# A change to a kernel

A Trainium2 kernel in raw Bass. Each change is traced through the code before it is run; then its result is given, and at the end why.

## The inputs

From the reference program:

~~~python
D_MODEL = 1024
BATCH = 1
SEQ = 256
DEPTH = 1
DEC_BATCH = 1
DEC_SEQ = 1024
PAST_LEN = 128
SSD_D_INNER = 1024
SSD_HEAD_DIM = 64
SSD_N_HEADS = SSD_D_INNER // SSD_HEAD_DIM
SSD_N_GROUPS = 2
SSD_D_STATE = 64
SSD_CONV = 5
SSD_CHUNK = 128
SSD_CONV_DIM = SSD_D_INNER + 2 * SSD_N_GROUPS * SSD_D_STATE
ATTN_HEADS = 8
ATTN_HEAD_DIM = 64
ATTN_V_DIM = 2 * ATTN_HEAD_DIM
ATTN_QK_WIDTH = ATTN_HEADS * 2 * ATTN_HEAD_DIM
ATTN_V_WIDTH = ATTN_HEADS * ATTN_V_DIM
Q_BLOCK = 128
REL_BUCKETS = 32
REL_MAX_DIST = 128
PEER_N_KEYS = 128
PEER_N_EXPERTS = PEER_N_KEYS * PEER_N_KEYS
PEER_HEADS = 8
PEER_D_KEY = 128
PEER_TOPK = 16
PEER_TOKEN_BLOCK = 128
IN_WIDTH = SSD_D_INNER + SSD_CONV_DIM + 2 * SSD_N_HEADS + 2 * ATTN_QK_WIDTH + ATTN_V_WIDTH + 2 * D_MODEL
EPS = 1e-6
kernel_name = "hybrid_ssd_diffattn_peer_encoder"
~~~

The reference program's inputs, by name, type and shape:

~~~text
x_prompt: float32 [1, 256, 1024]
x_sample: float32 [1, 1024, 1024]
rel_bias: float32 [32, 8]
norm1_gain: float32 [1, 1024]
w_in: float32 [1, 1024, 7456]
conv_w: float32 [1, 5, 1, 1280]
conv_b: float32 [1, 1280]
dt_bias_f: float32 [1, 16]
dt_bias_b: float32 [1, 16]
a_log_f: float32 [1, 16]
a_log_b: float32 [1, 16]
d_skip: float32 [1, 16]
ssd_norm_gain: float32 [1, 1024]
w_ssd_proj: float32 [1, 1024, 1024]
q_norm_gain: float32 [1, 64]
k_norm_gain: float32 [1, 64]
lambda_q1: float32 [1, 64]
lambda_k1: float32 [1, 64]
lambda_q2: float32 [1, 64]
lambda_k2: float32 [1, 64]
subln_gain: float32 [1, 128]
w_attn_proj: float32 [1, 1024, 1024]
w_out: float32 [1, 1024, 1024]
norm2_gain: float32 [1, 1024]
peer_w_q: float32 [1, 1024, 1024]
peer_sub_keys: float32 [1, 2, 128, 64]
peer_u: float32 [1, 16384, 1024]
peer_v: float32 [1, 16384, 1024]
~~~

## The kernel

This version passes the check below. Parts that the changes do not touch are left out, as marked.

~~~python
import math
from contextlib import ExitStack
import concourse.bass as bass
from concourse import mybir
F32 = mybir.dt.float32
U32 = mybir.dt.uint32
ALU = mybir.AluOpType
ACT = mybir.ActivationFunctionType
AX = mybir.AxisListType
P = 128
D = 1024
DC = D // P
PROMPT, SAMPLE = 256, 1024
T = PROMPT + SAMPLE
# ... lines 15 to 22 left out
ROW_Z, ROW_XBC, ROW_Q, ROW_K, ROW_GS, ROW_GA = 0, 1024, 2304, 3328, 4352, 5376
PROJ_TILES = 50
KEYS, TOPK, PHEADS = 128, 16, 8
REL, REL_MAX = 32, 128
GB = 4
GT = GB * P
TD = T - GT
DB = TD // P
# ... lines 31 to 35 left out
    def __init__(self, eng, sem, base=0):
        self.eng, self.sem, self.n = eng, sem, base
# ... lines 38 to 45 left out
class Consts:
# ... lines 47 to 51 left out
    def software_semaphore(self, name):
        return self.nc.alloc_semaphore(name=name)
# ... lines 54 to 75 left out
def project(nc, c, x, gain1, w_feat, w_v, conv_w, conv_b, vec32, feat, v_tok, dt_steps):
    with ExitStack() as ctx:
        sb = lambda n, s, d=F32: ctx.enter_context(nc.sbuf_tensor(n, s, d))
        sem = c.semaphore
        FR = mybir.dt.float32r
        PASSES = ((0, 0), (0, 1), (1, 0))
        opening = sb("opening", [P, 2 * (PADW + CONVW)])
        x_in = [opening[:, b * D:(b + 1) * D] for b in range(2)]
# ... lines 84 to 104 left out
        xt_done, x_hi = sem("p_xt_done"), sem("p_x_hi")
        x_lo = [sem(f"p_x_lo{q}") for q in range(2)]
# ... lines 107 to 132 left out
        with nc.Block() as block:
# ... lines 134 to 169 left out
            def _(act):
                def part_hi(piece, b, loads, dst, wide=D):
                    act.wait_ge(raw_in[b], 16 * loads)
                    nc.scalar.activation(dst, raw[b][:, 0:wide], ACT.Copy).then_inc(w_hi, 1)
                def x_part_hi(n):
                    for q in range(2):
                        act.wait_ge(xt_done, 2 * n + q + 1)
                        nc.scalar.activation(xn[0][:, 4 * q:4 * q + 4, n * P:(n + 1) * P], xt[q][:], ACT.Copy).then_inc(x_hi, 1)
                def square(n):
# ... lines 179 to 184 left out
                    nc.scalar.activation(x_sq, x_in[b][:], ACT.Square, accum_out=ms[:, b:b + 1]).then_inc(sq_done, 1)
# ... lines 186 to 257 left out
                for j in range(VB):
# ... lines 259 to 261 left out
                    nc.scalar.activation(thirds(out[0]), acc[0][:, :, 0:VN], ACT.Copy).then_inc(evacuated[0], 1)
# ... lines 263 to 276 left out
            def _(dve):
                dve.wait_ge(g1_in, 16)
                def scale_turned(n):
                    for q in range(2):
                        dve.wait_ge(x_turned, n * 2 + q + 1)
                        if n:
                            dve.wait_ge(x_lo[q], n)
                        nc.vector.tensor_tensor(xt[q][:], turned[q][:], g1[:, 4 * q:4 * q + 4].unsqueeze(2).broadcast_to([P, 4, P]),
                                                ALU.mult).then_inc(xt_done, 1)
                def x_part_lo(n):
                    at = (slice(None), slice(4, 8), slice(n * P, (n + 1) * P))
                    dve.wait_ge(x_hi, 2 * n + 2)
                    nc.vector.tensor_tensor(xn[1][at], xt[1][:], xn[0][at].bitcast(F32), ALU.subtract).then_inc(x_lo[1], 1)
                def mean(n):
                    b = n % 2
                    dve.wait_ge(sq_done, n + 1)
                    nc.vector.tensor_scalar(rt[:, b:b + 1], ms[:, b:b + 1], 1.0 / D, EPS, ALU.mult, ALU.add).then_inc(ms_done, 1)
                mean(0)
                for n in range(TB):
# ... lines 296 to 303 left out
                    nc.vector.tensor_scalar(x_nrm[b][:], x_in[b][:], ms[:, b:b + 1], None, ALU.mult).then_inc(x_scaled, 1)
# ... lines 305 to 360 left out
            def _(pe):
                def tile_part(s, b, half):
# ... lines 363 to 365 left out
                    if b == 0 and half == 0:
                        for q in range(2):
                            pe.wait_ge(x_lo[q], (t0 + tn) // P)
# ... lines 369 to 402 left out
                for tb in range(TB):
                    b = tb % 2
                    pe.wait_ge(evacuated[b], V0 + tb // 2)
                    for k in range(DC):
                        for i, (p, q) in enumerate(PASSES):
                            x_part = xn[p][:, k, tb * P:(tb + 1) * P]
# ... lines 409 to 415 left out
            def _(pool):
                def part_lo(piece, b, hi, lo, wide=D):
                    pool.wait_ge(w_hi, piece + 1)
                    nc.gpsimd.tensor_tensor(lo, raw[b][:, 0:wide], hi.bitcast(F32), ALU.subtract).then_inc(w_lo, 1)
                def x_part_lo(n):
                    at = (slice(None), slice(0, 4), slice(n * P, (n + 1) * P))
                    pool.wait_ge(x_hi, 2 * n + 1)
                    nc.gpsimd.tensor_tensor(xn[1][at], xt[0][:], xn[0][at].bitcast(F32), ALU.subtract).then_inc(x_lo[0], 1)
# ... lines 424 to 430 left out
                pool.wait_ge(x_lo[1], TB)
# ... lines 432 to 460 left out
                for tb in range(TB):
                    b = tb % 2
                    pool.wait_ge(evacuated[b], V0 + tb // 2 + 1)
                    pool.dma_start(v_tok[tb * P:(tb + 1) * P, :], out[b][:, 0:D]).then_inc(stored[b], 16)
# ... lines 465 to 470 left out
def ssd(nc, c, feat, dt_steps, d_col, gain, yn_feat, rpart):
# ... lines 472 to 488 left out
    FR = mybir.dt.float32r
    with ExitStack() as ctx:
        sb = lambda n, s, d=F32: ctx.enter_context(nc.sbuf_tensor(n, s, d))
        ps = lambda n, s: ctx.enter_context(nc.psum_tensor(n, s, F32))
        sem = c.semaphore
# ... lines 494 to 515 left out
        after, before, zero = (t[:, 0:P] for t in (xw[0][0], xw[0][1], xw[1][0]))
# ... lines 517 to 527 left out
        py = [ps(f"py{b}", [P, 512]) for b in range(2)]
# ... lines 529 to 537 left out
        first = [seg[:, j, :] for j in range(4)] + [t[:] for t in turn_bank]
# ... lines 539 to 549 left out
        x_in, z_in = [sem(f"s_x_in{j}") for j in range(3)], sem("s_z_in")
# ... lines 551 to 564 left out
        with nc.Block() as block:
            @block.sync
            def _(sp):
                sp.dma_start(steps3[:], dt_steps).then_inc(steps_in, 16)
                def load_x(q):
                    for j in range(2):
                        row = ROW_XBC + (2 * q + j) * P
                        sp.dma_start(xT[q % 3][j][:], feat[row:row + P, :]).then_inc(x_in[q % 3], 16)
                def load_z(q):
                    for j in range(2):
                        row = ROW_Z + (2 * q + j) * P
                        sp.dma_start(zT[j][:], feat[row:row + P, :]).then_inc(z_in, 16)
# ... lines 577 to 670 left out
            def _(act):
                def keep_turned(q, u):
                    act.wait_ge(x_turned, q * UNITS + u + 1)
                    bank = turn_bank[u % 2] if q == 0 else turn_bank[0]
                    nc.scalar.activation(x_tok[q % 2][:, 2 * u:2 * u + 2, :].rearrange("p a b -> p (a b)"), bank[:],
                                         ACT.Copy).then_inc(x_tok_done, 1)
# ... lines 677 to 685 left out
                for k in range(2 * TB):
                    act.wait_ge(pe_a, TB + 6 + k + 1)
                    nc.scalar.activation(cbT[:, k // TB, k % TB, :], py[k % 2][:, 0:P], ACT.Copy).then_inc(act_a, 1)
# ... lines 689 to 702 left out
                nc.scalar.activation(rows[:], seg[:], ACT.Copy).then_inc(row_hi, 1)
                def keep_y(n):
                    q, ch = divmod(n, TB)
                    act.wait_ge(y_done, n + 1)
                    nc.scalar.activation(y_all[:, 2 * q:2 * q + 2, ch * P:(ch + 1) * P],
                                         py[n % 2][:, 0:2 * P].rearrange("p (a b) -> p a b", a=2), ACT.Copy).then_inc(y_read, 1)
# ... lines 709 to 750 left out
                nc.scalar.activation(rpart[0][0:ROWS, :], rinv, ACT.Copy).then_inc(qk_hi, 1)
            @block.tensor
            def _(pe):
# ... lines 754 to 776 left out
                pe.wait_ge(x_in[0], 32)
# ... lines 778 to 811 left out
                def cumulate(n):
# ... lines 813 to 816 left out
                    for d in range(2):
# ... lines 818 to 822 left out
                        nc.tensor.matmul(ring[at % 3].rearrange("p (a b) -> p a b", a=4), ident_r[:],
                                         neg[d][:].unsqueeze(1).broadcast_to([P, 4, P]), start=False, stop=True).then_inc(masked, 1)
# ... lines 825 to 846 left out
                for n in range(2, LAST + 3):
                    if n < LAST:
                        cumulate(n)
                    for qn, u in ahead(TURNS_AT, n):
                        if qn < QUADS:
                            pe.wait_ge(x_in[qn % 3], 32 * (qn // 3 + 1))
# ... lines 853 to 892 left out
            def _(dve):
# ... lines 894 to 959 left out
                nc.vector.tensor_tensor(rows[64:P], seg[64:P], rows[64:P].bitcast(F32), ALU.subtract).then_inc(row_lo, 1)
# ... lines 961 to 1004 left out
def attention(nc, c, feat, v_tok, rel_bias, bucket_hot, q_gain, k_gain, lam_vecs, sub_gain, rpart, o_feat):
# ... lines 1006 to 1029 left out
    with ExitStack() as ctx:
        sb = lambda n, s, d=F32: ctx.enter_context(nc.sbuf_tensor(n, s, d))
        ps = lambda n, s: ctx.enter_context(nc.psum_tensor(n, s, F32))
        sem = c.semaphore
# ... lines 1034 to 1040 left out
        FR = mybir.dt.float32r
# ... lines 1042 to 1085 left out
        with nc.Block() as block:
            @block.sync
            def _(sp):
                for dst, src in ((rel[:], rel_bias), (hot, bucket_hot)):
                    sp.dma_start(dst, src).then_inc(tab_in, 16)
                def load_small():
                    for dst, src in ((qg[:], q_gain), (kg[:], k_gain), (sg_[:], sub_gain)):
                        sp.dma_start(dst, src).then_inc(small_in, 16)
                    sp.dma_start(lamv[:], lam_vecs.unsqueeze(0).broadcast_to([P, 4, HD])).then_inc(small_in, 16)
                for h in range(HEADS):
                    if h:
                        sp.wait_ge(spread_read, 6 * h)
                    for j, row in enumerate((ROW_Q, ROW_K)):
                        sp.dma_start(raw[j][:], feat[bass.ds(row + h * P, P), :]).then_inc(k_in, 16)
# ... lines 1100 to 1163 left out
            def _(act):
# ... lines 1165 to 1167 left out
                nc.scalar.activation(rtab_sb, scf[0:HEADS, :], ACT.Copy).then_inc(tab_copied, 1)
                def turn_copy(n, h):
                    for u, k, nk in uses[n]:
# ... lines 1171 to 1174 left out
                        nc.scalar.activation(wT[g][:, k:k + nk, col:col + P], tr[u % 2][:, 0:nk, :],
                                             ACT.Copy).then_inc(tr_read[u % 2], 1)
                def keep_output(g, h):
                    q0, qn = groups[g][0], groups[g][1]
                    act.wait_ge(pv_done[g], h + 1)
                    nc.scalar.activation(o_all[:, bass.ds(h, 1), q0:q0 + qn].rearrange("p a t -> p (a t)"),
                                         po[PO[g]][:, 0:qn], ACT.Copy).then_inc(po_read[PO[g]], 1)
# ... lines 1182 to 1226 left out
                nc.scalar.activation(rpart[0][0:ROWS, :], rinv[0:ROWS, :], ACT.Copy).then_inc(rinv_hi, 1)
# ... lines 1228 to 1334 left out
            def _(dve):
# ... lines 1336 to 1344 left out
                def rest_of_rinv(n):
                    dve.wait_ge(rinv_hi, n)
                    nc.vector.tensor_tensor(rpart[1][0:ROWS, :], rinv[0:ROWS, :], rpart[0][0:ROWS, :].bitcast(F32), ALU.subtract).then_inc(rinv_lo, 1)
# ... lines 1348 to 1424 left out
def mix(nc, c, feat, yn_feat, o_feat, w_ssd, w_attn, w_out, wo, mixed):
    FR = mybir.dt.float32r
    PASSES = ((0, 0), (0, 1), (1, 0))
    NT = 2 * DC
    with ExitStack() as ctx:
        sb = lambda n, s, d=F32: ctx.enter_context(nc.sbuf_tensor(n, s, d))
        sem = c.semaphore
# ... lines 1432 to 1447 left out
        landed = lambda k: mixed[:, k, :] if k < DC else piece[k % 2][:]
        with nc.Block() as block:
            @block.sync
            def _(sp):
# ... lines 1452 to 1463 left out
                def load_gate(n):
# ... lines 1465 to 1468 left out
                    row = (ROW_GS, ROW_GA)[n // DC] + n % DC * P
                    sp.dma_start(gate[n % 2][:], feat[row:row + P, :]).then_inc(gate_in[n % 2], 16)
# ... lines 1471 to 1490 left out
            def _(pool):
                def part_lo(n):
                    pool.wait_ge(w_hi, n + 1)
                    b = n % 2
                    nc.gpsimd.tensor_tensor(whole(w[b][1]), raw[b][:], whole(w[b][0]).bitcast(F32), ALU.subtract).then_inc(w_lo, 1)
# ... lines 1496 to 1498 left out
            def _(act):
                def piece_hi(k):
# ... lines 1501 to 1505 left out
                    nc.scalar.activation(src[0][:, k % DC, :], landed(k), ACT.Copy).then_inc(src_hi, 1)
                def part_hi(n):
# ... lines 1508 to 1510 left out
                    nc.scalar.activation(whole(w[n % 2][0]), raw[n % 2][:], ACT.Copy).then_inc(w_hi, 1)
# ... lines 1512 to 1545 left out
            def _(dve):
                def piece_lo(k):
                    dve.wait_ge(src_hi, k + 1)
                    nc.vector.tensor_tensor(src[1][:, k % DC, :], landed(k), src[0][:, k % DC, :].bitcast(F32),
                                            ALU.subtract).then_inc(src_lo, 1)
# ... lines 1551 to 1566 left out
def route(nc, c, x, wo, gain2, xn, w_q, keys, h_tok, hn_tok, routed, xn2_feat, expert_tok, gate_tok):
# ... lines 1568 to 1571 left out
    with ExitStack() as ctx:
        sb = lambda n, s, d=F32: ctx.enter_context(nc.sbuf_tensor(n, s, d))
        ps = lambda n, s: ctx.enter_context(nc.psum_tensor(n, s, F32))
        sem = c.semaphore
# ... lines 1576 to 1591 left out
        gates = [sb(f"r_gate{b}", [P, PHEADS, TOPK]) for b in range(2)]
# ... lines 1593 to 1607 left out
        x_in = [sem(f"r_x_in{b}") for b in range(2)]
# ... lines 1609 to 1616 left out
        last_stored = c.software_semaphore("r_last_stored")
        shift_done, exp_done, turned, kept, stored = (sem(f"r_{n}") for n in ("shift_done", "exp_done", "turned", "kept", "stored"))
        with nc.Block() as block:
            @block.sync
            def _(sp):
                for b in range(2):
                    sp.dma_start(xb[b][:], x[b * P:(b + 1) * P, :]).then_inc(x_in[b], 16)
# ... lines 1624 to 1628 left out
                for n in range(TB):
                    b, at = n % 2, slice(n * P, (n + 1) * P)
                    sp.wait_ge(h_done, n + 1)
                    sp.dma_start(h_tok[at, :], xb[b][:]).then_inc(h_stored[b], 16)
                    sp.wait_ge(hn_done, n + 1)
                    if n < GB:
                        sp.dma_start(hn_tok[at, :], hn[b][:]).then_inc(hn_stored[b], 16)
                    if n + 2 < TB:
                        sp.wait_ge(h_stored[b], 16 * (n // 2 + 1))
                        sp.dma_start(xb[b][:], x[(n + 2) * P:(n + 3) * P, :]).then_inc(x_in[b], 16)
# ... lines 1639 to 1642 left out
                sp.dma_start(routed[:, :, 0:T - P], out[:, :, 0:T - P]).then_inc(stored, 16)
                sp.wait_ge(kept, TB)
                sp.dma_start(routed[:, :, T - P:], out[:, :, T - P:]).then_inc(last_stored, 16)
                sp.wait_ge(stored, 16 * (TB - GB + 1))
                for b in range(2):
                    sp.wait_ge(h_stored[b], 16 * (TB // 2))
                    sp.wait_ge(hn_stored[b], 16 * ((GB + 1 - b) // 2))
# ... lines 1650 to 1677 left out
            def _(act):
                act.wait_ge(eps_done, 1)
                act.wait_ge(g2_in, 16)
                def root(n):
# ... lines 1682 to 1689 left out
                    nc.scalar.activation(rt[:, b:b + 1], ms[:, b:b + 1], ACT.Sqrt, scale=1.0 / D, bias=eps[:, 0:1]).then_inc(rt_done, 1)
                def scale_rows(n):
# ... lines 1692 to 1697 left out
                    nc.scalar.activation(hn[b][:], xb[b][:], ACT.Copy, scale=ms[:, b:b + 1]).then_inc(hn_done, 1)
# ... lines 1699 to 1705 left out
                def keep_queries(n, half):
# ... lines 1707 to 1709 left out
                    nc.scalar.activation(qb[:, half * HQ:(half + 1) * HQ, :], pq[:], ACT.Copy).then_inc(q_copied, 1)
                def gates_of(n):
                    act.wait_ge(shift_done, n + 1)
                    nc.scalar.activation(gates[n % 2][:], gates[n % 2][:], ACT.Exp).then_inc(exp_done, 1)
                def keep_turned(n):
                    act.wait_ge(turned, n + 1)
                    nc.scalar.activation(out[:, :, n * P:(n + 1) * P], turn_ps[:, 0:3, :], ACT.Copy).then_inc(kept, 1)
# ... lines 1717 to 1818 left out
            def _(dve):
                dve.wait_ge(rank_done, 1)
                PER = 12
                def sum_rows(n):
                    b = n % 2
                    dve.wait_ge(h_sum, n + 1)
                    dve.wait_ge(x_in[b], 16 * (n // 2 + 1))
# ... lines 1826 to 1844 left out
                def block_of(n, more):
# ... lines 1846 to 1897 left out
                    if 1 <= n <= GB:
                        nc.vector.scalar_tensor_tensor(out=expert_tok[:, n - 1, :], in0=pick[1][:], scalar=float(KEYS), in1=pick[0][:],
# ... lines 1900 to 1902 left out
                    step(nc.vector.scalar_tensor_tensor(out=topf[:, 0:8, 1:TOPK], in0=topi[:, 0:8, 1:TOPK], scalar=1.0,
                                                        in1=topi[:, 0:8, 0:TOPK - 1], op0=ALU.mult, op1=ALU.subtract))
# ... lines 1905 to 1913 left out
                    nc.vector.tensor_tensor(gate[:], best[:], best[:, :, 0:1].broadcast_to([P, PHEADS, TOPK]),
                                            ALU.subtract).then_inc(shift_done, 1)
                    settle()
                    nc.vector.tensor_tensor(hit[0][:], begins[:].unsqueeze(1).broadcast_to([P, SLOTS, TOPK]),
                                            posf[0][:].unsqueeze(2).broadcast_to([P, SLOTS, TOPK]), ALU.is_le).then_inc(marked[0], 1)
# ... lines 1919 to 1927 left out
                    nc.vector.tensor_tensor(hit[1][:], rank[:].unsqueeze(1).broadcast_to([P, SLOTS, TOPK]),
                                            posf[1][:].unsqueeze(2).broadcast_to([P, SLOTS, TOPK]), ALU.is_equal).then_inc(marked[1], 1)
# ... lines 1930 to 1933 left out
                def fold_last(j):
# ... lines 1935 to 1937 left out
                    nc.vector.tensor_tensor(h4, h4, topf[:, rows, :].unsqueeze(2).broadcast_to([P, PHEADS, TOPK, TOPK]),
# ... lines 1939 to 1948 left out
                                                    ALU.add).then_inc(pick_done[j], 1)
                for n in range(TB):
                    block_of(n, n > 0)
                fold_last(0)
# ... lines 1953 to 1959 stand in the diff
    ROUNDS = P // STEP
    ROWS = 3
    AHEAD = 2
# ... lines 1963 to 1965 left out
    with ExitStack() as ctx:
        sb = lambda n, s, d=F32: ctx.enter_context(nc.sbuf_tensor(n, s, d))
        sem = c.semaphore
# ... lines 1969 to 1973 left out
        first = [sb(f"g_first{b}", [P, GRP, KEYS]) for b in range(RING)]
        second = [sb(f"g_second{b}", [P, GRP, KEYS]) for b in range(RING)]
        out = [sb(f"g_out{b}", [P, KEYS, P]) for b in range(2)]
        acc = [ctx.enter_context(nc.psum_tensor(f"g_acc{b}", [P, GRP, KEYS], F32)) for b in range(RING)]
        key_ps = ctx.enter_context(nc.psum_tensor("g_key_ps", [P, KEYS], F32))
# ... lines 1979 to 1986 left out
        stored = [c.software_semaphore(f"g_stored{b}") for b in range(2)]
        with nc.Block() as block:
            @block.gpsimd
            def _(pool):
# ... lines 1991 to 2013 left out
                for n in range(DB * ROUNDS):
                    if n + 2 < DB * ROUNDS:
# ... lines 2016 to 2018 left out
            def _(sp):
                def load_routed(piece):
                    t0 = GT + piece * PIECE
# ... lines 2022 to 2027 stand in the diff
                    sp.dma_start(gates[:, :, bass.ds(n * P, P)].rearrange("b a t -> a b t"), out[b][:]).then_inc(stored[b], 16)
                for n in range(DB - 1):
                    store(n, n % 2)
                    if n == 1:
                        sp.wait_ge(routed_stored, 16)
# ... lines 2033 to 2035 left out
            def _(dve):
# ... lines 2037 to 2039 left out
                def marks(i):
                    for h in range(STAGES):
                        n = STAGES * i + h
                        dve.wait_ge(staged, n + 1)
                        for p in range(RING):
                            dve.wait_ge(summed[p], n)
                            nc.vector.tensor_tensor(first[p][:], key_ps[:].unsqueeze(1).broadcast_to([P, GRP, KEYS]),
                                                    now[h][:, 0, p * GRP:(p + 1) * GRP].unsqueeze(2).broadcast_to([P, GRP, KEYS]), ALU.is_equal)
# ... lines 2048 to 2052 left out
                with dve.Fori(0, DB * ROUNDS // STAGES) as i:
                    marks(i)
            @block.tensor
            def _(pe):
                with pe.Fori(0, DB * ROUNDS) as n:
# ... lines 2058 to 2067 left out
            def _(act):
                def mark(n, g):
# ... lines 2070 to 2075 left out
                    if not isinstance(n, int) or n:
# ... lines 2077 to 2081 left out
                def keep(n, b, j, g):
# ... lines 2083 to 2085 left out
                    nc.scalar.activation(dst, acc[p].rearrange("a t b -> a b t"), ACT.Copy).then_inc(kept[p], 1)
                def block_of(n, b, before, last=False):
                    if not isinstance(before, int) or before:
# ... lines 2089 to 2097 left out
                assert ROUNDS % STAGES == 0 and DB % 2 == 0
# ... lines 2099 to 2102 left out
                with act.Fori(1, DB // 2 - 1) as i:
                    for b in range(2):
                        block_of(2 * i + b, b, i)
                block_of(DB - 2, 0, DB // 2 - 1)
                block_of(DB - 1, 1, DB // 2 - 1, last=True)
                for p in range(RING):
# ... lines 2109 to 2115 stand in the diff
    QUARTERS = ((0, 0), (1, 0), (0, 1), (1, 1))
    NQ = len(QUARTERS)
    HALF = D // 2
    HELD = 4
    ORING = 4
    OT, RT = 2 * DB, 2 * (DB - 1)
    NEAR = DB
    RB = 2 * GB
    TOK_ROWS = GB * KEYS
    TURN = TOK_ROWS // (2 * RB)
    held_tile = lambda t: t // 2 == HELD
    ring = lambda t: t if t < 2 * HELD else t - 2
    bank = lambda t, odd: (RT * odd + ring(t)) % ORING
    assert 2 * RT % ORING == 0 and RB % GB == 0 and TURN % 2 == 0
    with ExitStack() as ctx:
# ... lines 2131 to 2141 stand in the diff
        v += [[sb(f"e_v{b}{j}", [P, D], FR) for j in range(2)] for b in range(1, 4)]
        g = [sb(f"e_g{b}", [P, TD]) for b in range(2)]
        w = [[sb(f"e_w{b}{j}", [P, TD], FR) for j in range(2)] for b in range(2)]
        acc = sb("e_acc", [P, DB, D])
# ... lines 2146 to 2153 stand in the diff
        g_in = [sem(f"e_g_in{b}") for b in range(2)]
        u_hi, u_lo, v_hi, v_lo = sem("e_u_hi"), sem("e_u_lo"), sem("e_v_hi"), sem("e_v_lo")
# ... lines 2156 to 2162 stand in the diff
        whole = lambda t: t.rearrange("p a b -> p (a b)")
        v_rows = v_exp.rearrange("a b d -> (a b) d")
        with nc.Block() as block:
            @block.sync
            def _(sp):
                def load_u(k, b):
                    sp.dma_start(u_raw[b][:], u_exp[bass.ds(k, 1)].rearrange("a p n -> (a p) n")).then_inc(u_in[b], 16)
                def load_v(k):
# ... lines 2171 to 2193 stand in the diff
                    if not first:
                        sp.wait_ge(v_lo, 2 * p + 1)
                        load_v(2 * p + 1)
                    sp.wait_ge(v_lo, 2 * p + 2)
# ... lines 2198 to 2200 left out
                    if more:
                        sp.wait_ge(u_lo, 2 * p + 3)
                        load_u(2 * p + 4, 0)
                    sp.wait_ge(wt_done, NQ * p + 4)
                    load_g(2 * p + 3, 1)
                ahead(0, first=True)
# ... lines 2207 to 2213 stand in the diff
                sp.wait_ge(v_lo, 2 * PAIRS - 1)
                load_v(2 * PAIRS - 1)
                sp.wait_ge(row_used, 2 * TOK_ROWS)
                sp.dma_start(y[0:GT, :].rearrange("(c p) n -> p c n", p=P), tok[:]).then_inc(y_out, 16)
                for n in range(DB):
                    if n == HELD:
                        sp.wait_ge(o_held, 2)
                    else:
                        sp.wait_ge(o_added, (PAIRS - 1) * RT + ring(2 * n) + 2)
                    sp.dma_start(y[GT + n * P:GT + (n + 1) * P, :], acc[:, n, :]).then_inc(y_out, 16)
                sp.wait_ge(y_out, 16 * (DB + 1))
# ... lines 2225 to 2231 stand in the diff
                    nc.scalar.activation(v[2 * odd + b][0][:], v_raw[:], ACT.Copy).then_inc(v_hi, 1)
                def period(p, odd, first=False, more=True):
                    if not first:
                        act.wait_ge(o_done, OT * (p - 1))
                        split_v(p, odd, 0)
                    for q, (b, s) in enumerate(QUARTERS):
# ... lines 2238 to 2243 left out
                        nc.scalar.activation(act_h[:, t0:t0 + tn], ph[q % 2][:, 0:tn], ACT.Gelu).then_inc(gelu_done, 1)
                        if s == 1 and more:
                            split_u(b, p + 2)
                        act.wait_ge(wt_done, NQ * p + q + 1)
                        if not first:
                            act.wait_ge(o_done, OT * (p - 1) + (NEAR if s == 0 else OT))
# ... lines 2250 to 2259 stand in the diff
                period(1, 1)
                with act.Fori(1, TURN // 2) as i:
                    for odd in range(2):
                        period(2 * i + odd, odd)
# ... lines 2264 to 2271 left out
            def _(pool):
                def rest_u(k):
                    b = k % 2
                    pool.wait_ge(u_hi, k + 1)
                    nc.gpsimd.tensor_tensor(whole(u[b][1]), u_raw[b][:], whole(u[b][0]).bitcast(F32), ALU.subtract).then_inc(u_lo, 1)
                def fetch(r):
                    if r >= RB:
                        pool.wait_ge(row_used, r - RB + 1)
# ... lines 2280 to 2291 stand in the diff
                def first_product(p, q, terms, first):
                    b, s = QUARTERS[q]
                    t0, tn = SPAN[s]
                    for i in terms:
                        kk, (j, m) = i // 3, ((0, 0), (0, 1), (1, 0))[i % 3]
                        if first and q == 0 and i % 3 == 0:
                            pe.wait_ge(x_lo, kk + 1)
                        ins = nc.tensor.matmul(ph[q % 2][:, 0:tn], u[b][j][:, kk, :], xs[m][:, kk, t0:t0 + tn],
# ... lines 2300 to 2322 left out
                def quarter(p, q, odd, tiles, chunks, first, last=False):
                    b, _ = QUARTERS[q]
                    if not last:
                        if q < 2:
                            pe.wait_ge(u_lo, 2 * p + q + 1)
# ... lines 2328 to 2330 left out
                    for n, (back, t) in enumerate(tiles):
# ... lines 2332 to 2335 left out
                        if back and not first:
                            second_product(p - 1, t, 1 - odd, isinstance(p, int) and p == 1, last)
# ... lines 2338 to 2349 left out
                    for odd in range(2):
                        period(2 * i + odd, odd)
                period(PAIRS, 0, last=True)
            @block.vector
# ... lines 2354 to 2364 stand in the diff
                    a = act_h[:, t0:t0 + tn]
                    if s == 0:
                        dve.wait_ge(g_in[b], 16 * (p + 1))
                    dve.wait_ge(gelu_done, NQ * p + q + 1)
                    nc.vector.tensor_tensor(a, a, g[b][:, t0:t0 + tn], ALU.mult).then_inc(wt_done, 1)
                def rest(p, q):
# ... lines 2371 to 2373 left out
                    nc.vector.tensor_tensor(w[b][1][:, t0:t0 + tn], act_h[:, t0:t0 + tn], w[b][0][:, t0:t0 + tn].bitcast(F32),
                                            ALU.subtract).then_inc(w_lo, 1)
                def rest_u(k, b):
                    dve.wait_ge(u_hi, k + 1)
                    nc.vector.tensor_tensor(whole(u[b][1]), u_raw[b][:], whole(u[b][0]).bitcast(F32), ALU.subtract).then_inc(u_lo, 1)
                def rest_v(p, odd, b):
                    hi, lo = v[2 * odd + b]
                    dve.wait_ge(v_hi, 2 * p + b + 1)
                    nc.vector.tensor_tensor(lo[:], v_raw[:], hi[:].bitcast(F32), ALU.subtract).then_inc(v_lo, 1)
# ... lines 2383 to 2390 left out
                def dot(p, r):
                    m = r % RB
                    dve.wait_ge(row_in[m], 16 * (2 * p + r // RB + 1))
                    nc.vector.scalar_tensor_tensor(out=row[m][:], in0=row[m][:], scalar=1.0, in1=tok[:, m % GB, :],
                                                   op0=ALU.mult, op1=ALU.mult, accum_out=dots[r // RB][:, m:m + 1]).then_inc(row_used, 1)
                    if m == RB - 1:
                        dve.wait_ge(row_used, 2 * RB * p + r + 1)
                        nc.vector.tensor_copy(slot[:, bass.ds(2 * RB * p + r + 1 - RB, RB)], dots[r // RB][:]).then_inc(dots_kept, 1)
                def blend(p, r):
                    m = r % RB
                    dve.wait_ge(row_in[m], 16 * (2 * p + r // RB + 1))
                    dve.wait_ge(row_used, 2 * RB * p + r - GB + 1)
                    nc.vector.scalar_tensor_tensor(out=tok[:, m % GB, :], in0=row[m][:],
                                                   scalar=slot[:, bass.ds(2 * RB * (p - TURN) + r, 1)], in1=tok[:, m % GB, :],
                                                   op0=ALU.mult, op1=ALU.add).then_inc(row_used, 1)
                def weigh_slots():
# ... lines 2407 to 2413 stand in the diff
                        for r in rows:
                            if last:
                                pass
                            elif blending:
                                blend(p, r)
                            else:
                                dot(p, r)
# ... lines 2421 to 2425 left out
                                add_output(p, t, odd, first)
                    if not first:
                        weights(p - 1, 3)
                        if turning:
# ... lines 2430 to 2458 stand in the diff
                    outputs(1, 7)
                    row_work(7)
                    if not last and not first:
                        weights(p, 1)
                    row_work(8)
                    if not last and not first:
                        rest(p, 1)
                    row_work(9)
                    outputs(1, 10)
                    row_work(10, 11)
                    outputs(1, 11)
                    row_work(12)
                    if not last:
                        weights(p, 2)
                    row_work(13)
# ... lines 2474 to 2478 left out
                    row_work(14)
                    outputs(0, 1)
                    row_work(15)
                    outputs(0, 2)
                assert OT == 12 and 2 * RB == 16
# ... lines 2484 to 2500 left out
def encoder_block(nc, a, y):
# ... lines 2502 to 2504 left out
    v_tok, dt_steps = scratch("v_tok_dram", (T, D)), scratch("dt_steps_dram", (P, 3 * TB * 2 * SSD_HEADS))
    yn_feat, o_feat = scratch("yn_feat_dram", (D, T)), scratch("o_feat_dram", (D, T))
    h_tok, xn2_feat = scratch("h_tok_dram", (T, D)), scratch("xn2_feat_dram", (D, T))
    hn_tok = scratch("hn_tok_dram", (GT, D))
    routed = scratch("routed_dram", (P, 3, T))
    gates = scratch("gates_dram", (KEYS, KEYS, TD))
    with ExitStack() as ctx:
        expert_tok = ctx.enter_context(nc.sbuf_tensor("expert_tok", [P, GB, KEYS], U32))
        gate_tok = ctx.enter_context(nc.sbuf_tensor("gate_tok", [P, GB, KEYS], F32))
        with ExitStack() as front:
# ... lines 2515 to 2517 left out
            with ExitStack() as qk_norms:
                rpart = [qk_norms.enter_context(nc.sbuf_tensor(f"rpart{j}", [P, 512], mybir.dt.float32r)) for j in range(2)]
# ... lines 2520 to 2523 left out
                c.end_stage()
            with nc.sbuf_tensor("xn2", [P, DC, T], F32) as xn2, nc.sbuf_tensor("wo", [P, DC, D], F32) as wo:
                mix(nc, c, feat, yn_feat, o_feat, a["w_ssd"], a["w_attn"], a["w_out"], wo, xn2)
# ... lines 2527 to 2536 stand in the diff
    return w.reshape(DC, P, -1).transpose(1, 0, 2)
def column(v):
    return v.reshape(-1, P).T
def bucket_hot():
    import numpy as np
    first = (0, 1, 2, 3, 4, 5, 6, 7, 8, 12, 16, 23, 32, 46, 64, 91)
# ... lines 2543 to 2545 left out
def kernel(**inputs):
# ... lines 2547 to 2552 left out
    ends = np.cumsum((D, CONV_TILES * P, 2 * SSD_HEADS, D, D, D, D, D))
    w_xbc_z, w_dt, w_q, w_k, w_v, w_gates = (w_in[:, :ends[1]], w_in[:, ends[1]:ends[2]], w_in[:, ends[2]:ends[3]],
                                             w_in[:, ends[3]:ends[4]], w_in[:, ends[4]:ends[5]], w_in[:, ends[5]:])
    by_k2 = lambda e: e.reshape(KEYS, KEYS, D).transpose(1, 0, 2)
    laid = dict(
        x=np.concatenate([given["x_prompt"].reshape(PROMPT, D), given["x_sample"].reshape(SAMPLE, D)]),
# ... lines 2559 to 2576 left out
        gain2_row=w["norm2_gain"].reshape(1, D),
        u_rows=by_k2(w["peer_u"]).reshape(KEYS * KEYS, D),
        w_q=rows(w["peer_w_q"]),
        keys=w["peer_sub_keys"].transpose(0, 2, 1).reshape(P, KEYS),
        u_exp=by_k2(w["peer_u"]).reshape(KEYS, KEYS, DC, P).transpose(0, 3, 2, 1).reshape(KEYS, P, DC * KEYS),
        v_exp=by_k2(w["peer_v"]),
# ... lines 2583 to 2593 left out
~~~

## The check

Each version is built for the chip and then run in the instruction-level simulator with its race detector on. The run must end, and the outputs must be finite and agree with the reference within bounds. A version can fail by a data race, a semaphore race, a deadlock, NaN or inf, wrong values, a read of memory that it has not written, or a refusal by the build. The simulator fills memory that was never written with NaN and refuses most reads of bytes that still belong to an earlier tile. The race detector takes semaphore waits and drains, with what follows from them, as order. Queue order serves between TensorE's matmuls and transposes, except in the row-tile case below; on another engine it does not order a compute instruction's write after an earlier compute instruction's read, whatever the distance. It also counts as data races, when nothing orders them, two engines on one PSUM bank and 32-partition quadrant, reads included; two matmuls from different row tiles of one tiling mode into one bank and quadrant; and two Pool instructions in which different Q7 cores both read or both write the same 16 partitions, the cores being counted from each operand's start partition. A wait on an engine's compute instruction covers its earlier compute instructions. Most reads of SBUF or PSUM bytes last written under another tensor's name are refused, padding included.

## Change 1, to the kernel above

~~~diff
--- before.py
+++ after.py
@@ -1953,7 +1953,7 @@
                 finish(TB - 1)
                 fold_last(1)
     return last_stored
-def spread_gates(nc, c, routed, routed_stored, gates):
+def spread_gates(nc, c, routed, routed_stored, gates, x_lo, tok, u_raw, landed, xn2_feat, hn_tok, u_exp):
     GRP = 4
     RING = 4
     STEP = GRP * RING
@@ -2022,6 +2022,12 @@
                     sp.dma_start(r[piece % 2][:], routed[:, :, t0:t0 + PIECE]).then_inc(r_in[piece % 2], 16)
                 for piece in range(2):
                     load_routed(piece)
+                u_landed, x_landed, tok_landed = landed
+                for b in range(2):
+                    sp.dma_start(u_raw[b][:], u_exp[b:b + 1].rearrange("a p n -> (a p) n")).then_inc(u_landed, 16)
+                for k in range(DC):
+                    sp.dma_start(x_lo[:, k, :].bitcast(F32), xn2_feat[k * P:(k + 1) * P, GT:]).then_inc(x_landed, 16)
+                sp.dma_start(tok[:], hn_tok.rearrange("(c p) n -> p c n", p=P)).then_inc(tok_landed, 16)
                 def store(n, b):
                     for p in range(RING):
                         sp.wait_ge(kept[p], (n + 1) * ROUNDS)
@@ -2109,7 +2115,7 @@
                     act.wait_ge(kept[p], DB * ROUNDS)
                 act.dma_start(gates[:, :, (DB - 1) * P:DB * P].rearrange("b a t -> a b t"), out[1][:]).then_inc(stored[1], 16)
     return stored
-def experts(nc, c, xs, xn2_feat, h_tok, hn_tok, gates, gates_stored, gain2_row, expert_tok, gate_tok, u_exp, v_exp, u_rows, y):
+def experts(nc, c, x_part, tok, u_raw, landed, h_tok, gates, gates_stored, gain2_row, expert_tok, gate_tok, u_exp, v_exp, u_rows, y):
     FR = mybir.dt.float32r
     PAIRS = KEYS // 2
     SPAN = ((0, TD // 2), (TD // 2, TD // 2))
@@ -2131,11 +2137,12 @@
         sb = lambda n, s, d=F32: ctx.enter_context(nc.sbuf_tensor(n, s, d))
         ps = lambda n, s: ctx.enter_context(nc.psum_tensor(n, s, F32))
         sem = c.semaphore
-        u_raw, v_raw = [sb(f"e_u_raw{b}", [P, DC * P]) for b in range(2)], sb("e_v_raw", [P, D])
+        xs = [sb("e_x_hi", [P, DC, TD], FR), x_part]
+        u_landed, x_landed, tok_landed = landed
+        v_raw = sb("e_v_raw", [P, D])
         u = [[sb(f"e_u{b}{j}", [P, DC, P], FR) for j in range(2)] for b in range(2)]
         v = [[sb(f"e_v0{j}", [P, D], FR) for j in range(2)]]
         row = [sb(f"e_row{m}", [P, D]) for m in range(RB)]
-        tok = sb("e_tok", [P, GB, D])
         act_h = sb("e_act", [P, TD])
         dots = [sb(f"e_dots{b}", [P, RB]) for b in range(2)]
         slot = sb("e_slot", [P, TOK_ROWS])
@@ -2146,8 +2153,6 @@
         ph = [ps(f"e_ph{b}", [P, 512]) for b in range(2)]
         held = ps("e_held", [P, D])
         po = [ps(f"e_po{q}", [P, HALF]) for q in range(ORING)]
-        landing = [t[:, 0:TD] for t in (*row[1:8], act_h)]
-        x_in = [sem(f"e_x_in{k}") for k in range(DC)]
         x_hi, x_lo = sem("e_x_hi"), sem("e_x_lo")
         h_in = [sem(f"e_h_in{s}") for s in range(2)]
         u_in, v_in = [sem(f"e_u_in{b}") for b in range(2)], sem("e_v_in")
@@ -2156,7 +2161,7 @@
         h_done, gelu_done = sem("e_h_done"), sem("e_gelu_done")
         wt_done, w_hi, w_lo = sem("e_wt_done"), sem("e_w_hi"), sem("e_w_lo")
         o_done, o_added, o_held, y_out = sem("e_o_done"), sem("e_o_added"), sem("e_o_held"), sem("e_y_out")
-        tok_in, gain_in, tok_scaled = sem("e_tok_in"), sem("e_gain_in"), sem("e_tok_scaled")
+        h_gt_in, gain_in, tok_scaled = sem("e_h_gt_in"), sem("e_gain_in"), sem("e_tok_scaled")
         row_in = [c.software_semaphore(f"e_row_in{m}") for m in range(RB)]
         row_used, dots_kept = sem("e_row_used"), sem("e_dots_kept")
         slot_gelu, slot_weighted = sem("e_slot_gelu"), sem("e_slot_weighted")
@@ -2171,23 +2176,18 @@
                     sp.dma_start(v_raw[:], v_exp[bass.ds(k, 1)].rearrange("a p n -> (a p) n")).then_inc(v_in, 16)
                 def load_g(k, b):
                     sp.dma_start(g[b][:], gates[bass.ds(k, 1)].rearrange("a p n -> (a p) n")).then_inc(g_in[b], 16)
-                load_u(0, 0)
-                for k in range(DC):
-                    sp.dma_start(landing[k], xn2_feat[k * P:(k + 1) * P, GT:]).then_inc(x_in[k], 16)
-                load_u(1, 1)
                 load_v(0)
-                sp.dma_start(tok[:], hn_tok.rearrange("(c p) n -> p c n", p=P)).then_inc(tok_in, 16)
-                sp.dma_start(row[0][:], gain2_row.broadcast_to([P, D])).then_inc(gain_in, 16)
-                for b in range(2):
-                    sp.wait_ge(gates_stored[b], 16 * (DB // 2))
+                sp.wait_ge(gates_stored[0], 16 * (DB // 2))
+                sp.dma_start(row[RB - 1][:], gain2_row.broadcast_to([P, D])).then_inc(gain_in, 16)
+                sp.wait_ge(u_lo, 1)
+                load_u(2, 0)
+                sp.wait_ge(gates_stored[1], 16 * (DB // 2))
                 for b in range(2):
                     load_g(b, b)
                 sp.wait_ge(v_lo, 1)
                 load_v(1)
                 for s, (lo, n) in enumerate(((0, NEAR // 2), (NEAR // 2, DB - NEAR // 2))):
                     sp.dma_start(acc[:, lo:lo + n, :], h_tok[GT + lo * P:GT + (lo + n) * P, :].rearrange("(c p) n -> p c n", p=P)).then_inc(h_in[s], 16)
-                sp.wait_ge(u_lo, 1)
-                load_u(2, 0)
                 def ahead(p, first=False, more=True):
                     sp.wait_ge(u_lo, 2 * p + 2)
                     load_u(2 * p + 3, 1)
@@ -2207,7 +2207,7 @@
                 with sp.Fori(1, TURN) as p:
                     ahead(p)
                 sp.wait_ge(row_used, TOK_ROWS)
-                sp.dma_start(tok[:], h_tok[0:GT, :].rearrange("(c p) n -> p c n", p=P)).then_inc(tok_in, 16)
+                sp.dma_start(tok[:], h_tok[0:GT, :].rearrange("(c p) n -> p c n", p=P)).then_inc(h_gt_in, 16)
                 with sp.Fori(TURN, PAIRS - 2) as p:
                     ahead(p)
                 ahead(PAIRS - 2, more=False)
@@ -2225,7 +2225,10 @@
             @block.scalar
             def _(act):
                 def split_u(b, n):
-                    act.wait_ge(u_in[b], 16 * n)
+                    if isinstance(n, int) and n == 1:
+                        act.wait_ge(u_landed, 32)
+                    else:
+                        act.wait_ge(u_in[b], 16 * (n - 1))
                     nc.scalar.activation(whole(u[b][0]), u_raw[b][:], ACT.Copy).then_inc(u_hi, 1)
                 def split_v(p, odd, b):
                     act.wait_ge(v_in, 16 * (2 * p + b + 1))
@@ -2250,10 +2253,12 @@
                         nc.scalar.activation(w[b][0][:, t0:t0 + tn], act_h[:, t0:t0 + tn], ACT.Copy).then_inc(w_hi, 1)
                         if q == 0:
                             split_v(p, odd, 1)
+                act.wait_ge(gates_stored[0], 16 * (DB // 2))
                 split_u(0, 1)
                 for k in range(DC):
-                    act.wait_ge(x_in[k], 16)
-                    nc.scalar.activation(xs[0][:, k, :], landing[k], ACT.Copy).then_inc(x_hi, 1)
+                    if k == 0:
+                        act.wait_ge(x_landed, 16 * DC)
+                    nc.scalar.activation(xs[0][:, k, :], x_part[:, k, :].bitcast(F32), ACT.Copy).then_inc(x_hi, 1)
                 split_u(1, 1)
                 split_v(0, 0, 0)
                 period(0, 0, first=True)
@@ -2280,12 +2285,15 @@
                     slot, n = r % TOK_ROWS // GB, r % GB
                     pool.indirect_dma_start(out=row[r % RB][:], out_offset=None, in_=u_rows if r < TOK_ROWS else v_rows,
                                             in_offset=bass.IndirectOffsetOnAxis(ap=expert_tok[:, n, slot:slot + 1], axis=0)).then_inc(row_in[r % RB], 16)
+                pool.wait_ge(gates_stored[0], 16 * (DB // 2))
+                for r in range(RB - 1):
+                    fetch(r)
                 rest_u(0)
                 rest_u(1)
                 pool.wait_ge(v_hi, 1)
                 nc.gpsimd.tensor_tensor(v[0][1][:], v_raw[:], v[0][0][:].bitcast(F32), ALU.subtract).then_inc(v_lo, 1)
                 pool.wait_ge(tok_scaled, GB)
-                for r in range(2 * TOK_ROWS):
+                for r in range(RB - 1, 2 * TOK_ROWS):
                     fetch(r)
             @block.tensor
             def _(pe):
@@ -2354,11 +2362,11 @@
             def _(dve):
                 for k in range(DC):
                     dve.wait_ge(x_hi, k + 1)
-                    nc.vector.tensor_tensor(xs[1][:, k, :], landing[k], xs[0][:, k, :].bitcast(F32), ALU.subtract).then_inc(x_lo, 1)
-                dve.wait_ge(tok_in, 16)
+                    nc.vector.tensor_tensor(xs[1][:, k, :], x_part[:, k, :].bitcast(F32), xs[0][:, k, :].bitcast(F32), ALU.subtract).then_inc(x_lo, 1)
+                dve.wait_ge(tok_landed, 16)
                 dve.wait_ge(gain_in, 16)
                 for n in range(GB):
-                    nc.vector.tensor_tensor(tok[:, n, :], tok[:, n, :], row[0][:], ALU.mult).then_inc(tok_scaled, 1)
+                    nc.vector.tensor_tensor(tok[:, n, :], tok[:, n, :], row[RB - 1][:], ALU.mult).then_inc(tok_scaled, 1)
                 def weights(p, q):
                     b, s = QUARTERS[q]
                     t0, tn = SPAN[s]
@@ -2407,7 +2415,7 @@
                     dve.wait_ge(slot_gelu, 1)
                     by_block = slot.rearrange("p (s n) -> p n s", n=GB)
                     nc.vector.tensor_tensor(by_block, by_block, gate_tok[:], ALU.mult).then_inc(slot_weighted, 1)
-                    dve.wait_ge(tok_in, 32)
+                    dve.wait_ge(h_gt_in, 16)
                     dve.wait_ge(slot_weighted, 1)
                 def period(p, odd, first=False, second=False, blending=False, turning=False, more=True, last=False):
                     def row_work(*rows):
@@ -2430,29 +2438,36 @@
                             rest(p - 1, 3)
                             weigh_slots()
                     if first:
+                        row_work(0, 1, 2, 3, 4, 5)
                         for q in range(2):
                             weights(p, q)
                             rest(p, q)
-                    row_work(0)
+                    else:
+                        row_work(0)
                     if not first and not turning:
                         rest(p - 1, 3)
                     outputs(1, 3)
                     if not first and not last:
                         rest_u(2 * p + 1, 1)
-                    row_work(1)
+                    if not first:
+                        row_work(1)
                     outputs(1, 4)
                     if not first and not last:
                         rest_v(p, odd, 0)
-                    row_work(2)
+                    if not first:
+                        row_work(2)
                     outputs(1, 5)
-                    row_work(3)
+                    if not first:
+                        row_work(3)
                     if not last and not first:
                         weights(p, 0)
-                    row_work(4)
+                    if not first:
+                        row_work(4)
                     if not last and not first:
                         rest(p, 0)
                     outputs(1, 6)
-                    row_work(5)
+                    if not first:
+                        row_work(5)
                     if not last:
                         rest_v(p, odd, 1)
                     row_work(6)
@@ -2527,10 +2542,13 @@
                 c.end_stage()
                 routed_stored = route(nc, c, a["x"], wo, a["gain2"], xn2, a["w_q"], a["keys"], h_tok, hn_tok, routed, xn2_feat, expert_tok, gate_tok)
                 c.end_stage()
-        xs = [ctx.enter_context(nc.sbuf_tensor(f"e_x{j}", [P, DC, TD], mybir.dt.float32r)) for j in range(2)]
-        gates_stored = spread_gates(nc, c, routed, routed_stored, gates)
+        x_lo = ctx.enter_context(nc.sbuf_tensor("e_x_lo", [P, DC, TD], mybir.dt.float32r))
+        tok = ctx.enter_context(nc.sbuf_tensor("e_tok", [P, GB, D], F32))
+        u_raw = [ctx.enter_context(nc.sbuf_tensor(f"e_u_raw{b}", [P, DC * P], F32)) for b in range(2)]
+        landed = [c.software_semaphore(f"e_landed_{name}") for name in ("u", "x", "tok")]
+        gates_stored = spread_gates(nc, c, routed, routed_stored, gates, x_lo, tok, u_raw, landed, xn2_feat, hn_tok, a["u_exp"])
         c.end_stage()
-        experts(nc, c, xs, xn2_feat, h_tok, hn_tok, gates, gates_stored, a["gain2_row"], expert_tok, gate_tok, a["u_exp"], a["v_exp"], a["u_rows"], y)
+        experts(nc, c, x_lo, tok, u_raw, landed, h_tok, gates, gates_stored, a["gain2_row"], expert_tok, gate_tok, a["u_exp"], a["v_exp"], a["u_rows"], y)
 def tiles(w):
     return w.reshape(DC, P, -1, P).transpose(2, 1, 0, 3)
 def rows(w):
~~~

### Trace

1. The hunks in order.
 - `spread_gates` gains `x_lo, tok, u_raw, landed`, and its SP queue now loads `u_raw`, `x_lo` and `tok` from `u_exp`, `xn2_feat` and `hn_tok`.
 - `experts` allocates `e_x_hi`, takes `x_part`, `tok` and `u_raw` from outside, and drops `landing` and `x_in`.
 - `tok_in` becomes `h_gt_in` for the second `tok` load.
 - SP start order: the gain goes to `row[RB - 1]` after `gates_stored[0]`; `load_u(2, 0)` moves ahead of `load_g`.
 - `split_u` waits `u_landed` for n=1, else `u_in[b] >= 16 * (n - 1)`.
 - ACT and Pool wait `gates_stored[0]`; Pool issues `fetch(0..6)` first.
 - DVE splits `x_part` in place, scales `tok` by `row[7]`, and waits `h_gt_in >= 16` before blending.
 - First period: `row_work(0, 1, 2, 3, 4, 5)` moves ahead of the first weights.
 - `encoder_block` allocates the shared tensors and three software semaphores.

2. Space. Previously `e_x0` and `e_x1` took 2 * 8 * 768 * 4 = 49152 bytes outside the stages. Now `e_x_lo` takes 24576, `e_tok` 16384 and two `e_u_raw` 8192, which is 49152 again. Inside `experts`, 24576 leaves (`u_raw` and `tok`) and 24576 arrives (`e_x_hi`). The total is unchanged.

3. Do the early loads read DRAM that is complete? `route` ends with waits on `stored >= 16 * (TB - GB + 1)` = 112, and on `hn_stored[b] >= 32` for both b. These cover two `hn_tok` stores per parity, and 112 equals six stores plus the main `routed` store; the six are in left-out lines. Only `last_stored` stays open, and its destination is `routed`, which these loads do not read. Its source is `out` of `route`, allocated after `xn2` (40 KiB) and `wo` (32 KiB); a new 48 KiB block in the place of those two does not reach it under stacked allocation. No conflict is shown.

4. Semaphore counts. `u_landed` receives two increments of 16 and is awaited at 32, the full total. `x_landed` receives eight, awaited at 128. `tok_landed` receives one, awaited at 16. None is awaited at a partial count, so the Trainium skill's warning about several DMAs sharing one semaphore is met. `load_u(2, 0)` makes `u_in[0]` 16, and `split_u(0, 2)` waits 16 * 1. `load_u(3, 1)` makes `u_in[1]` 16, and `split_u(1, 2)` waits 16. For pair 30, n=32 waits 496, which is 31 loads. These agree.

5. Is the in-place split safe? ACT reads `x_part[:, k, :]` after `x_landed`, writes `xs[0]`, then increments `x_hi`. DVE waits `x_hi >= k + 1` before writing `xs[1][:, k, :]`, the same bytes as its first input. ACT's read is thus complete, and the DMA write is ordered through ACT. PE waits `x_lo >= kk + 1`, so it reads the DVE result as float32r. Both vector operands are in SBUF. Closed.

6. Can the start deadlock? SP waits `u_lo >= 1`. That needs Pool's `rest_u(0)`, which follows seven fetches and `u_hi >= 1`; ACT supplies `u_hi` after `gates_stored[0]` and `u_landed`, both from earlier DMAs. DVE's scaling needs `gain_in`, issued before SP waits `u_lo`. `fetch(7)` needs `tok_scaled >= 4`, and DVE reaches that before any dot. `dot(0, 0..5)` need only fetches 0..5. There is no cycle.

7. Row slots. `row[7]` holds the gain until `tok_scaled >= GB`; `fetch(7)` comes after `pool.wait_ge(tok_scaled, GB)`, so its overwrite is ordered. Fetches 0..6 use other slots. `fetch(8)` waits `row_used >= 1`. The ring is closed for rows.

8. What orders `dot(0, 0)` after the scaling of `tok[:, 0, :]`? The writer is `tensor_tensor(tok[:, n, :], tok[:, n, :], row[RB - 1][:], ALU.mult).then_inc(tok_scaled, 1)`, n=0..3. The reader is `in1=tok[:, m % GB, :]` in `dot`, whose only wait is `row_in[m] >= 16`. Before the change Pool did `pool.wait_ge(tok_scaled, GB)` and then every fetch, so `row_in[0]` carried completion of all four writes. Now `fetch(0)` follows only `gates_stored[0]`, and `row_in[0]` can reach 16 before scaling starts.

9. Does another line carry it? In the first period, `row_work(0, 1, 2, 3, 4, 5)` precedes `weights(0, 0)`, so the wait on `gelu_done` and its chain come too late. Printed DVE lines between scaling and dots contain no wait on `tok_scaled`. Dots 0..3 read `tok` blocks 0..3, each written four DVE instructions earlier; dots 4 and 5 read blocks 0 and 1 again. The Trainium skill's Vector page says the DRAIN does not make a same-engine read-after-write safe, although it also reports that one intervening operation removed the stale read on silicon. The check takes waits and drains as order, and distance is neither. The kernel uses waits for such pairs itself: `dve.wait_ge(slot_weighted, 1)` before `blend` reads `slot`, and `dve.wait_ge(row_used, ...)` before the copy of `dots`. The call lines of `period` on DVE are left out; the printed lines leave this pair unordered.

10. A second place: early dots write `dots[0]` without `gates_stored[1]`, whereas formerly `g_in` came first. The last store from `out[1]` of `spread_gates` may still be reading. Whether `e_dots` overlaps `g_out1` depends on allocations left out, so this stays possible only.

11. Middle and late trips. For r=16, `fetch` waits `row_used >= 9`, so its dot has the scaling behind it through `row_in`. `dot(0, 7)` likewise inherits `tok_scaled` through `fetch(7)`. `h_gt_in >= 16` covers the single reload of `tok`, issued after `row_used >= 512`, when all dots are complete. Only the early dots are exposed.

12. Weighing. Counts, capacity, the in-place split and progress hold. The first fault expected is the missing order between the `tok` scaling and dots 0..5, independent of timing for a detector that asks for a wait. The remaining doubt is whether same-engine read-after-write four instructions apart is accepted. The forecast is a data race.

Verdict before the run: it fails with a data race (chance of passing: 35 in 100).

### Result

The version failed with a data race.

~~~text
RaceCondition: Single-core race (core 0)
READ(e_tok) without proper synchronization with prior op WRITE(e_tok) which is DVE instruction #3569, but this READ is only synchronized with DVE instructions through #3560.
Prior Instruction I-20209 : DVE TensorTensor wait:S[e_gain_in]>=16 out=[dt.float32@e_tok_set:[[4096, 128], [1, 1024]]] in=[dt.float32@e_tok_set:[[4096, 128], [1, 1024]], dt.float32@e_row7_set:[[1024, 128], [1, 1024]]] op=AluOpType.mult  update:S[e_tok_scaled]++1
Current Instruction I-20214 : DVE TensorScalarPtr wait:S[e_row_in0]>=16 out=[dt.float32@e_row0_set:[[1024, 128], [1, 1024]], dt.float32@e_dots0_set:[[8, 128], [1, 1]]] in=[dt.float32@e_row0_set:[[1024, 128], [1, 1024]], 1, dt.float32@e_tok_set:[[4096, 128], [1, 1024]]] op0=AluOpType.mult reverse0=False op1=AluOpType.mult reverse1=False apply_transpose=False is_tensor_scalar_addr=False is_scalar_tensor_tensor=True is_tensor_tensor_scan=False negate_second_output=False  update:S[e_row_used]++1
~~~

## Trying a fix

Steps 8 and 9 found this. DVE I-20214, the dot gated by `e_row_in0` >= 16, reads `e_tok` after scaling write I-20209 (#3569), with order only through #3560. A repair must put a wait on `tok_scaled` before the dots; once after the scaling loop covers all six early ones.

~~~diff
--- before.py
+++ after.py
@@ -2368,4 +2368,5 @@
                 for n in range(GB):
                     nc.vector.tensor_tensor(tok[:, n, :], tok[:, n, :], row[RB - 1][:], ALU.mult).then_inc(tok_scaled, 1)
+                dve.wait_ge(tok_scaled, GB)
                 def weights(p, q):
                     b, s = QUARTERS[q]
~~~

`tok_scaled` gets exactly GB increments, all from DVE instructions before the new wait, so it can be met and orders every `tok` block before dots 0 to 5. Space and other counts stay. The remaining risk is step 10: an early write of `dots[0]` might meet the last read of `out[1]`. The former `landing` used `act_h`, just below `dots`, without waiting for that store, which makes an overlap unlikely. A pass is expected. Chance of passing: 84 in 100.

The patched version passed the check.

The run confirms that the wait closes the reported pair and that no second fault shows in the simulator; the patched version was not run on a chip. The patch cures the fault. "A repair must put a wait on `tok_scaled` before the dots" is too strong: issuing the fetches after Pool's `tok_scaled` wait again would also order them, but would lose the early fetches. The patch gives up only letting dot 0 start before the last scaling completes.

## Why change 1 failed

The rule comes from the check: outside TensorE, a read after a write on the same engine needs a wait or a drain, or an order that follows from them, that covers the write. Distance in the queue does not supply it.

In the passing kernel above, Pool ran `pool.wait_ge(tok_scaled, GB)` before every fetch, so `row_in` carried the scaling to DVE.

On a chip harm is unlikely (not run). The Trainium skill's Vector engine page says DRAIN does not make such a read safe, but measured that one intervening DVE operation removed the stale read. Here three stand between each of the first four dots and its write. That is a measurement, not a guarantee, and the checker is stricter.

The trace in hindsight. The forecast was right. Steps 8 and 9 decided it, and they hold. Step 9 noted that the call lines of `period` are left out; the message confirms that they supply no order. The doubt in step 12, whether four instructions of distance would be accepted, is settled: the checker refuses it. Step 10's second suspicion, early writes to `dots[0]` before `gates_stored[1]`, rested on left-out allocations. The patched version keeps that order unchanged and passes, so the check does not object to it. The same pass supports the closings in steps 3 to 7 as far as the simulator goes.

To carry over. When a prefetch is hoisted above a wait on its issuing queue, check whether that wait also carried another buffer's order to the consumer. Here `row_in` had covered the scaling of `tok`, even on the same engine.
